# A change to a kernel

A Trainium2 kernel in raw Bass. Each change is traced through the code before it is run; then its result is given, and at the end why.

## The inputs

From the reference program:

~~~python
D_MODEL = 1024
BATCH = 1
SEQ = 2048
DEPTH = 1
GRID_W = 64
CTX_LEN = 256
N_BRANCH = 4
BR_W = D_MODEL // 4
HEAD_DIM = 64
N_HEADS = BR_W // HEAD_DIM
CHUNK = 128
NA_ROWS = 8
NA_COLS = 16
LORA_W = 64
LORA_A = 64
RW_IN = 3 * BR_W + LORA_W + LORA_A
POOL_WINDOWS = (2, 4, 8, 16)
EPS = 1e-6
GN_EPS = 64e-5
IN_COLS = 10 * BR_W + RW_IN + N_BRANCH * D_MODEL
SEGMENTS = (("gm_u", BR_W), ("gm_v", BR_W), ("gm_g", BR_W),
            ("na_q", BR_W), ("na_k", BR_W), ("na_v", BR_W), ("na_g", BR_W),
            ("rw_in", RW_IN), ("rw_g", BR_W),
            ("pl_p", BR_W), ("pl_g", BR_W),
            ("merge", N_BRANCH * D_MODEL))
kernel_name = "hybrid_gmlp_natten_rwkv7_pool_dit"
_drawn_inputs = setup_inputs
def setup_inputs(seed: int = 0) -> dict:
    key = jax.random.key(seed)
    ks = jax.random.split(key, 32)
    f32 = jnp.float32
    def nrm(k, shape, s):
        return jax.random.normal(k, shape, f32) * s
    L, D, H, N = DEPTH, D_MODEL, N_HEADS, HEAD_DIM
    return {
        "x": nrm(ks[0], (BATCH, SEQ, D), 1.0),
        "c": nrm(ks[1], (BATCH, D), 1.0),
        "ctx": nrm(ks[2], (BATCH, CTX_LEN, D), 1.0),
        "c_ctx": nrm(ks[3], (D,), 1.0),
        "ada_w": nrm(ks[4], (L, D, 3 * D), 0.5 * D ** -0.5),
        "ada_b": nrm(ks[5], (L, 3 * D), 0.02),
        "norm_g": 1.0 + nrm(ks[6], (L, D), 0.05),
        "w_in": nrm(ks[7], (L, D, IN_COLS), D ** -0.5),
        "gm_ln_g": 1.0 + nrm(ks[8], (L, H, N), 0.05),
        "gm_ln_b": nrm(ks[9], (L, H, N), 0.02),
        "gm_ws": nrm(ks[10], (L, H, CHUNK, CHUNK), CHUNK ** -0.5),
        "gm_bs": 1.0 + nrm(ks[11], (L, H, CHUNK), 0.05),
        "na_rpb": nrm(ks[12], (L, H, 2 * NA_ROWS - 1, 2 * NA_COLS - 1), 0.1),
        "rw_mu": jax.random.uniform(ks[13], (L, RW_IN), f32, 0.0, 1.0),
        "rw_w0": jax.random.uniform(ks[14], (L, 2, BR_W), f32, -6.0, -1.0),
        "rw_w2": nrm(ks[15], (L, 2, LORA_W, BR_W), 0.1),
        "rw_a0": nrm(ks[16], (L, 2, BR_W), 0.1),
        "rw_a2": nrm(ks[17], (L, 2, LORA_A, BR_W), 0.1),
        "rw_kk": 0.85 + nrm(ks[18], (L, BR_W), 0.05),
        "rw_ka": 1.0 + nrm(ks[19], (L, BR_W), 0.05),
        "rw_rk": nrm(ks[20], (L, H, N), 0.1),
        "rw_gn_g": 1.0 + nrm(ks[21], (L, BR_W), 0.05),
        "rw_gn_b": nrm(ks[22], (L, BR_W), 0.02),
        "pl_w": nrm(ks[23], (L, H, N, N), N ** -0.5),
        "pl_scale": 1.0 + nrm(ks[24], (L, BR_W), 0.1),
        "w_br": nrm(ks[25], (L, N_BRANCH, BR_W, D), BR_W ** -0.5),
        "w_out": nrm(ks[26], (L, D, D), D ** -0.5),
        "final_g": 1.0 + nrm(ks[27], (D,), 0.05),
    }
def setup_inputs(seed=0):
    import zlib
    import numpy as np
    out = dict(_drawn_inputs(seed))
    spreads = {}
    factors = {'ctx': 3.475,
     'c_ctx': 2.74,
     'ada_b': 3.502,
     'norm_g': 3.258,
     'gm_ln_g': 22.473,
     'gm_ln_b': 50.59,
     'gm_bs': 21.47,
     'na_rpb': 200.0,
     'rw_w2': 6.31,
     'rw_a0': 8.0,
     'rw_kk': 199.707,
     'rw_ka': 4.63,
     'rw_gn_g': 51.897,
     'rw_gn_b': 200.0,
     'pl_scale': 16.559}
    for name, (base, spread) in spreads.items():
        noise = np.random.default_rng([zlib.crc32(name.encode()), seed]).standard_normal(out[name].shape)
        drawn = base * np.exp(spread * noise) if base else spread * noise
        out[name] = __import__('jax').numpy.asarray(drawn.astype(out[name].dtype))
    for name, factor in factors.items():
        out[name] = (out[name] * factor).astype(out[name].dtype)
    return out
~~~

## The kernel

This version passes the check below. Parts that the changes do not touch are left out, as marked.

~~~python
import numpy as np
import concourse.bass as bass
from concourse import mybir
from contextlib import ExitStack
F32 = mybir.dt.float32
F32R = mybir.dt.float32r
ALU = mybir.AluOpType
ACT = mybir.ActivationFunctionType
AX = mybir.AxisListType
P = 128
D = 1024
KT = D // P
CTX = 256
SEQ = 2048
NT = CTX + SEQ
BLK = 512
# ... lines 17 to 22 left out
Z_CTX, Z_LAT = 1, CTX + 2
# ... lines 24 to 27 left out
def hinted_loop(nc, eng, first, end):
    return nc.Fori(first, end, engines=bass.OrderedEngineSet([eng.engine]), hint_back_edge=True)
class Signal:
    def __init__(self, ctx, nc, name):
        self.sem = ctx.enter_context(nc.semaphore(name))
# ... lines 33 to 41 left out
def front_stage(nc, t, s):
    HALF = SEQ // 2
    NTURN, SINGLE, LAST = 30, 13, 59
# ... lines 45 to 51 stand in the diff
    with ExitStack() as ctx:
        sb = lambda name, shape, dt=F32: ctx.enter_context(nc.sbuf_tensor(name, shape, dt))
        sem = lambda name: ctx.enter_context(nc.semaphore(name))
# ... lines 55 to 57 left out
        hh, hl = sb("h_hi", [P, 7, 4, BLK], F32R), sb("h_lo", [P, 7, 4, BLK], F32R)
        wh, wl = sb("w_hi", [P, 7, 4, P], F32R), sb("w_lo", [P, 7, 4, P], F32R)
        raw = sb("w_raw", [P, 4, 4, P])
        zs = sb("z_slots", [P, 4, BLK])
        with ExitStack() as early:
            st = early.enter_context(nc.sbuf_tensor("h_stage", [P, KT, HALF], F32))
        craw = sb("h_ctx", [P, KT, CTX])
        ch, cl = sb("h_ctx_hi", [P, 3, 4, CTX], F32R), sb("h_ctx_lo", [P, 3, 4, CTX], F32R)
# ... lines 66 to 73 stand in the diff
        by_block = ps[:, 1, :].rearrange("p (m j q) -> p j m q", m=4, q=32)
        c_in, small_in, silu_c, ones_ready, ident_ready = (sem(n) for n in ("c_in", "mod_small_in", "silu_c_set", "ones_ready", "ident_ready"))
        ada_in, sc_zero, mod_ps, rows_set, mod_turned, mod_set = ([sem(f"ada_in{j}") for j in range(4)], sem("sc_zero"), sem("mod_products"),
                                                                  sem("mod_rows_set"), sem("mod_turned"), sem("mod_set"))
        step = Signal(ctx, nc, "mod_step")
        x_in, row_in = [sem(f"x_in{i}") for i in range(4)], sem("late_rows_in")
# ... lines 80 to 86 stand in the diff
        ev, gated, c_ev = sem("evicted"), sem("gates_done"), sem("ctx_evicted")
        stored = [sem(n) for n in ("z_11_stored", "z_21_stored", "z_22_stored", "z_12_stored")]
        c_stored, zero_set, zero_out = [sem("ctx_0_stored"), sem("ctx_1_stored")], sem("zero_cols_set"), sem("zero_cols_out")
        s["front_semaphores"] = range(c_in.num, zero_out.num + 1)
        block = ctx.enter_context(nc.Block())
        V, A, T, G = nc.vector, nc.scalar, nc.tensor, nc.gpsimd
        x_rows = t["x"].rearrange("a (n p) d -> p (a n) d", p=P)
        ctx_rows = t["ctx"].rearrange("a (n p) d -> p (a n) d", p=P)
# ... lines 95 to 100 stand in the diff
        def _(sp):
            def load_raw(q, at):
                k = slice(0, 4) if q in (A11, A21) else slice(4, 8)
                sp.dma_start(raw[:, q, :, :], w_cols[:, k, bass.ds(at + (P if q in (A21, A22) else 0), P)]).then_inc(raw_in[q], 16)
            def reload(q, turn, at):
                sp.wait_ge(w_lo, turn * 7 + (7 + {A11: 4, A21: 5, A22: 6, A12: 7}[q]))
                load_raw(q, at)
            def store(q, col, half, n, gates):
                at = (half * 2 + (1 if q in (Z22, Z12) else 0)) * BLK
# ... lines 110 to 147 stand in the diff
                    reload(q, turn, at)
                sp.wait_ge(ev, turn * 7 + 7)
                store(Z11, 2 * SINGLE, half, turn, False)
                store(Z12, 2 * SINGLE, half, turn, False)
                sp.sem_inc(stored[Z21], 16)
                sp.sem_inc(stored[Z22], 16)
# ... lines 154 to 158 left out
            for i in range(4):
                sp.dma_start(x0[:, 2 * i:2 * i + 2, :], x_rows[:, 2 * i:2 * i + 2, :]).then_inc(x_in[i], 16)
            w = t["ada_w"].rearrange("l (k p) n -> p (l k) n", p=P)
            for j in range(4):
                sp.dma_start(ada[:, 2 * j:2 * j + 2, :], w[:, 2 * j:2 * j + 2, 0:2 * D]).then_inc(ada_in[j], 16)
                if j == 1:
                    for q in (A11, A12, A21, A22):
                        load_raw(q, 0)
            for q in (A11, A21, A22, A12):
                reload(q, -1, 2 * P)
            sp.wait_ge(zero_set, 1)
# ... lines 170 to 190 stand in the diff
                turn_of(1, n, n * 2, n * 2 + 4, c=n - 4)
            turn_of(1, 6, 12, 16)
            with hinted_loop(nc, sp, 7, 11) as n:
# ... lines 194 to 197 left out
            with hinted_loop(nc, sp, 14, 28) as n:
                turn_of(1, n, n * 2 - 28, n * 2 + 3, gates=8)
            turn_of(1, 28, 28, None, gates=8)
            turn_of(1, 29, 30, None, gates=8)
            for q in range(4):
                sp.wait_ge(stored[q], 16 * 2 * NTURN)
            for i in range(2):
                sp.wait_ge(c_stored[i], 16 * 6)
            sp.wait_ge(zero_out, 48)
        @block.gpsimd
        def _(pool):
            G.memset(s["ones"][:], 1.0).then_inc(ones_ready, 1)
# ... lines 210 to 227 stand in the diff
                A.activation(junk, x, ACT.Square, accum_out=ss[:, at:at + 1]).then_inc(sq_done, 1)
                act.wait_ge(sq_done, n + 1)
# ... lines 230 to 239 stand in the diff
                    last = A.activation(to(k), ps[:, 4 + k // 4, (k % 4) * P:(k % 4 + 1) * P], ACT.Identity,
                                        bias=s["mod"][:, v, k:k + 1], scale=s["gscale"][:, v, k:k + 1])
                last.then_inc(mod_a, 1)
            def copy_turned(m):
                act.wait_ge(turned, m + 1)
                A.copy(st[:, 4:8, m * P:(m + 1) * P], ps[:, 5 if m % 2 == 0 else 3, :].rearrange("p (k t) -> p k t", k=4)).then_inc(copied_a, 1)
            def modulate_first(j):
                for k in range(4, 8):
                    cols = st[:, k, j * BLK:(j + 1) * BLK]
                    last = A.activation(cols, cols, ACT.Identity, bias=s["mod"][:, 0, k:k + 1], scale=s["gscale"][:, 0, k:k + 1])
                last.then_inc(mod_a, 1)
            def split_w(turn, i):
                q = W_SOURCE[i]
                if not is_turn(turn, 0):
                    act.wait_ge(p_done, turn * 7 + (i - 6))
                if i in (0, 2, 5):
                    act.wait_ge(raw_in[q], turn * 16 + 16)
                else:
                    act.wait_ge(w_sum, turn * 4 + {1: 2, 3: 4, 4: 4, 6: 4}[i])
                A.copy(wh[:, i, :, :], raw[:, q, :, :]).then_inc(w_hi, 1)
            def split_h(half, o):
# ... lines 261 to 270 stand in the diff
                    A.activation(zs[:, q, :], zs[:, q, :], ACT.Sigmoid).then_inc(gated, 1)
            def ctx_out(turn, c, i):
                act.wait_ge(p_done, turn * 7 + (3, 6)[i])
                if not is_turn(c, 0):
                    act.wait_ge(c_stored[i], c * 16)
                A.copy(zc[:, i, :], ps[:, 3 + i, 0:CTX]).then_inc(c_ev, 1)
# ... lines 277 to 280 left out
            for m in range(NX):
                if m % 2 == 0:
                    act.wait_ge(x_in[m // 2], 16)
                mean_square(m, x0[:, m, :], m)
                if m >= 1:
                    copy_turned(m - 1)
            copy_turned(NX - 1)
# ... lines 288 to 290 left out
            A.copy(rows, ps[:, 0, :]).then_inc(rows_set, 1)
            act.wait_ge(mod_set, 1)
            act.wait_ge(copied_a, NX)
# ... lines 294 to 300 stand in the diff
            with hinted_loop(nc, act, 1, 9) as n:
                late_rows(n + (NX - 1))
                split_w(n + 1, 0)
                normalise(n + (NX - 1))
                split_w(n + 1, 1)
                split_w(n + 1, 2)
                modulate(n + (NX - 1), lambda k: st[:, k, bass.ds(n * P - P, P)], 0)
                for i in range(3, 7):
                    split_w(n + 1, i)
            with hinted_loop(nc, act, 9, 14) as n:
                for i in range(7):
                    split_w(n + 1, i)
            with hinted_loop(nc, act, 14, 29) as n:
                for i in range(7):
                    split_w(n + 1, i)
                gates(n)
# ... lines 317 to 331 stand in the diff
            for c in range(2):
                n = 2 * NX + c
# ... lines 334 to 338 left out
                if c == 0:
                    act.wait_ge(h_lo, 14)
# ... lines 341 to 343 left out
            act.wait_ge(mod_a, 2 + NX + 2)
            for i in range(2):
                A.copy(ch[:, i, :, :], craw[:, 4 * i:4 * i + 4, :]).then_inc(c_hi, 1)
# ... lines 347 to 349 left out
            A.copy(ch[:, 2, :, :], craw[:, 0:4, :]).then_inc(c_hi, 1)
# ... lines 351 to 367 left out
            with hinted_loop(nc, act, 14, 29) as n:
                for i in range(7):
                    split_w(n + 31, i)
                gates(n + 30)
            gates(LAST)
        @block.vector
        def _(dve):
            def recip(n, at):
                dve.wait_ge(rms_done, n + 1)
                V.reciprocal(rs[:, at:at + 1], rt[:, at:at + 1]).then_inc(rs_done, 1)
            def normalise(m):
                recip(m, m)
                dve.wait_ge(rs_done, m + 1)
                V.tensor_scalar(x0[:, m, :], x0[:, m, :], rs[:, m:m + 1], None, ALU.mult).then_inc(x_normed, 1)
            def copy_turned(m):
                dve.wait_ge(turned, m + 1)
                V.tensor_copy(st[:, 0:4, m * P:(m + 1) * P], ps[:, 4 if m % 2 == 0 else 2, :].rearrange("p (k t) -> p k t", k=4)).then_inc(copied_v, 1)
            def modulate_first(j):
                for k in range(4):
                    cols = st[:, k, j * BLK:(j + 1) * BLK]
# ... lines 388 to 395 stand in the diff
                    dve.wait_ge(raw_in[A22], turn * 16 + 16)
                    V.tensor_tensor(raw[:, A21, :, :], raw[:, A21, :, :], raw[:, A22, :, :], ALU.add).then_inc(w_sum, 1)
                elif n == 1:
                    dve.wait_ge(w_sum, turn * 4 + 1)
                    V.tensor_tensor(raw[:, A11, :, :], raw[:, A21, :, :], raw[:, A11, :, :], ALU.subtract).then_inc(w_sum, 1)
                elif n == 2:
                    V.tensor_tensor(raw[:, A12, :, :], raw[:, A12, :, :], raw[:, A11, :, :], ALU.subtract).then_inc(w_sum, 1)
                else:
                    V.tensor_tensor(raw[:, A11, :, :], raw[:, A22, :, :], raw[:, A11, :, :], ALU.subtract).then_inc(w_sum, 1)
            def split_w(turn, i):
                dve.wait_ge(w_hi, turn * 7 + (i + 1))
                V.tensor_tensor(wl[:, i, :, :], raw[:, W_SOURCE[i], :, :], wh[:, i, :, :].bitcast(F32), ALU.subtract).then_inc(w_lo, 1)
            def evict(turn, n):
                q = {2: Z11, 4: Z22, 5: Z21, 6: Z12}.get(n)
                to = part[:, {0: 0, 1: 1, 3: 2}[n], :] if q is None else zs[:, q, :]
                dve.wait_ge(p_done, turn * 7 + (n + 1))
                if q is not None and not is_turn(turn, 0):
                    dve.wait_ge(stored[q], turn * 16)
                if n == 0 and not is_turn(turn, 0):
                    dve.wait_ge(ev, turn * 7 - 1)
                if n in (0, 2):
                    V.tensor_copy(to, ps[:, 0, :]).then_inc(ev, 1)
                    return
                if n in (1, 4):
                    dve.wait_ge(ev, turn * 7 + n)
                V.tensor_tensor(to, ps[:, BANK[n], :], part[:, {1: 0, 3: 0, 4: 2, 5: 0, 6: 1}[n], :], ALU.add).then_inc(ev, 1)
            def turn_of(turn, x=None):
                if x is not None:
                    recip(*x)
                evict(turn, 0)
                evict(turn, 1)
                split_w(turn + 1, 0)
                sum_w(turn + 1, 0)
                sum_w(turn + 1, 1)
                evict(turn, 2)
                split_w(turn + 1, 1)
                split_w(turn + 1, 2)
                sum_w(turn + 1, 2)
                evict(turn, 3)
                sum_w(turn + 1, 3)
                split_w(turn + 1, 3)
                evict(turn, 4)
                split_w(turn + 1, 4)
                evict(turn, 5)
                split_w(turn + 1, 5)
                evict(turn, 6)
                split_w(turn + 1, 6)
            def single(half):
# ... lines 444 to 446 left out
                V.tensor_copy(part[:, 0, :], ps[:, 0, :]).then_inc(ev, 1)
# ... lines 448 to 454 left out
                V.tensor_copy(zs[:, Z11, :], ps[:, 0, :]).then_inc(ev, 2)
                dve.wait_ge(ev, turn * 7 + 1)
                V.tensor_tensor(zs[:, Z12, :], ps[:, 2, :], part[:, 0, :], ALU.add).then_inc(ev, 4)
# ... lines 458 to 487 left out
            for v in range(2):
                step.mark(V.tensor_tensor(s["mod"][:, v, 0:16].rearrange("p (j m) -> p j m", m=4), by_block[:, :, :, v],
                                          bias[:].rearrange("p (j m) -> p j m", m=4), ALU.add))
            dve.wait_ge(step.sem, step.n)
            for v in range(2):
                last = V.scalar_tensor_tensor(s["gscale"][:, v, :], s["mod"][:, v, KT:2 * KT], 1.0, ng[:], ALU.add, ALU.mult)
            last.then_inc(mod_set, 1)
            dve.wait_ge(mod_set, 1)
            dve.wait_ge(copied_v, NX)
            modulate_first(0)
            modulate_first(1)
            q11, q12, q21, q22 = quarter(0, 0), quarter(0, 1), quarter(1, 0), quarter(1, 1)
            dve.wait_ge(mod_a, 1)
            dve.wait_ge(mod_v, 2)
            V.tensor_tensor(q12, q22, q12, ALU.subtract).then_inc(t_v, 1)
            split_h(0, B11)
            dve.wait_ge(t_v, 1)
# ... lines 505 to 558 stand in the diff
            evict(30, 6)
            for i in range(3, 7):
                split_w(31, i)
            turn_of(31, (2 * NX, 8))
            turn_of(32, (2 * NX + 1, 8))
            def split_ctx(i):
                dve.wait_ge(c_hi, i + 1)
                V.tensor_tensor(cl[:, i, :, :], craw[:, 4 * (i % 2):4 * (i % 2) + 4, :], ch[:, i, :, :].bitcast(F32), ALU.subtract).then_inc(c_lo, 1)
            split_ctx(0)
            split_ctx(1)
            V.tensor_tensor(craw[:, 0:4, :], craw[:, 4:8, :], craw[:, 0:4, :], ALU.subtract).then_inc(c_sum, 1)
            turn_of(33)
            split_ctx(2)
            with hinted_loop(nc, dve, 34, 43) as n:
# ... lines 573 to 576 left out
            for n in range(7):
                evict(LAST, n)
        @block.tensor
        def _(pe):
            def turn_rows(n, x, bank):
                pe.wait_ge(x_normed, n + 1)
                for k in range(KT):
                    last = T.transpose(ps[:, bank + k // 4, (k % 4) * P:(k % 4 + 1) * P], x[:, k * P:(k + 1) * P], s["ident"][:])
                last.then_inc(turned, 1)
# ... lines 586 to 588 left out
                    T.matmul(out, wh[:, i, k, :], lo[:, o, k, :], start=False, stop=False, skip_group_check=not first)
                    last = T.matmul(out, wl[:, i, k, :], hi[:, o, k, :], start=False, stop=(k == 3), skip_group_check=not first)
                return last
# ... lines 592 to 598 stand in the diff
                    pe.wait_ge(ev, turn * 7 - 1)
                if i == 4 and not is_turn(turn, 0):
                    pe.wait_ge(ev, turn * 7)
                if i in (2, 3, 5, 6):
                    pe.wait_ge(ev, turn * 7 + {2: 1, 3: 2, 5: 4, 6: 5}[i])
                last = mm(ps[:, BANK[i], :], i, hh, hl, i, STARTS[i])
                if c is not None and i in (0, 2, 4, 5):
                    if i == 0:
                        pe.wait_ge(c_lo, 3)
                    if i in (0, 4) and not is_turn(c, 0):
                        pe.wait_ge(c_ev, c * 2 + (-1 if i == 0 else 0))
                    last = mm(ps[:, 3 if i < 4 else 4, 0:CTX], i, ch, cl, {0: 0, 2: 1, 4: 0, 5: 2}[i], i in (0, 4))
                last.then_inc(p_done, 1)
            def turn_of(turn, fresh=None, c=None, x=None):
                product(turn, 0, fresh, c)
# ... lines 614 to 620 stand in the diff
                turn = half * NTURN + SINGLE
                pe.wait_ge(w_lo, turn * 7 + 7)
                pe.wait_ge(ev, turn * 7)
                mm(ps[:, 2, :], 0, hh, hl, T1, True)
                mm(ps[:, 0, :], 0, hh, hl, B11, True).then_inc(p_done, 2)
                mm(ps[:, 2, :], 2, hh, hl, B22, False)
                pe.wait_ge(ev, turn * 7 + 1)
                mm(ps[:, 0, :], 2, hh, hl, B21, False).then_inc(p_done, 5)
            pe.wait_ge(ident_ready, 1)
            for m in range(NX):
# ... lines 631 to 633 left out
                turn_rows(m, x0[:, m, :], 4 if m % 2 == 0 else 2)
# ... lines 635 to 667 left out
class Results:
    def __init__(self, ctx, nc, name, results):
        self.sem = ctx.enter_context(nc.semaphore(name))
# ... lines 671 to 690 left out
def recurrence_local_stage(nc, t, s, chain):
    with ExitStack() as ctx:
        sb = lambda name, shape, dt=F32: ctx.enter_context(nc.sbuf_tensor(name, shape, dt))
        sem = lambda name: ctx.enter_context(nc.semaphore(name))
# ... lines 695 to 708 left out
        XZ, G = sb("inv_and_t", [P, 2, 2, 2, 2, CH]), sb("inv_g", [P, 2, 2, 2, CH])
# ... lines 710 to 760 left out
        def _(sp):
            def load(n):
# ... lines 763 to 766 left out
                sp.dma_start(zin[:], t["zT"][T_RW:T_RG, :, bass.ds(c0, RB + 2)].rearrange("k p t -> p k t")).then_inc(z_in, 16)
# ... lines 768 to 778 left out
            def turn(n, more):
                for d in range(2):
# ... lines 781 to 783 left out
                    sp.dma_start(t["gT"][d, :, :, bass.ds(n * RB, RB)].rearrange("m p t -> p m t"), gst[:]).then_inc(g_stored, 16)
                    main_a.after(sp, n, f"Y1.{d}")
                    sp.dma_start(t["yT"][d, :, :, bass.ds(n * RB, RB)].rearrange("m p t -> p m t"), yst[:]).then_inc(y_stored, 16)
                    if d == 0:
                        prep_v.after(sp, n, "bonus")
                        sp.dma_start(t["bonusT"][:, :, bass.ds(n * RB, RB)].rearrange("m p t -> p m t"), bst[:]).then_inc(b_stored, 16)
# ... lines 790 to 799 left out
        def _(pool):
            def neighbours(n):
# ... lines 802 to 804 left out
                nc.gpsimd.tensor_tensor(nbr[:], zin[:, :, 0:RB], zin[:, :, 2:RB + 2], ALU.add).then_inc(nbr_set, 1)
            def prologue():
# ... lines 807 to 809 left out
                for v, b in enumerate(LEVELS):
                    n = CH // (2 * b)
                    view = lambda m: m.rearrange("p (n h b) -> p n h b", h=2, b=b)
                    for d in range(2):
                        for h in range(2):
                            rows = slice(h * CH, (h + 1) * CH)
# ... lines 816 to 820 left out
                for h in range(2):
                    rows = slice(h * CH, (h + 1) * CH)
# ... lines 823 to 841 left out
        V, A, T = nc.vector, nc.scalar, nc.tensor
# ... lines 843 to 897 left out
                own(V.scalar_tensor_tensor(AR[:, d, 0, :, :], kk[:], -1.0, EX[:], ALU.mult, ALU.mult), "A")
# ... lines 899 to 1061 left out
        def _(pe):
# ... lines 1063 to 1085 left out
            def unit(n, d, nxt):
# ... lines 1087 to 1114 left out
                def turn_rows(v):
                    if v == 1:
                        if d:
                            main_a.after(pe, n, "V.0")
                        else:
                            prep_a.after(pe, n, "knorm")
                    else:
                        main_a.after(pe, n, f"Bt0.{d}" if v == 2 else f"Bt1.{d}" if v == 3 else f"Kt.{d}")
                    if v < 3:
                        tok = slice((v - 1) * P, v * P)
                        for p in range(2):
                            T.transpose(ps[:, 7, p * P:(p + 1) * P], AR[:, d, 0, p, tok], s["ident"][:])
                        for p in range(2):
                            last = T.transpose(ps[:, 7, 256 + p * P:256 + (p + 1) * P], Bh[:, d, p, tok], s["ident"][:])
                    else:
                        for g in range(2):
                            for p in range(2):
                                src = Kh[:, d, p, g * P:(g + 1) * P] if v == 3 else zf[:, 4 + p, g * P:(g + 1) * P]
                                last = T.transpose(ps[:, 7, g * 256 + p * P:g * 256 + (p + 1) * P], src, s["ident"][:])
                    done(last, f"T{v}.")
# ... lines 1135 to 1221 left out
        chain = {"P": ctx.enter_context(nc.sbuf_tensor("chunk_p", [P, 2, NC_ALL, 2, CH], F32)),
                 "Q": ctx.enter_context(nc.sbuf_tensor("chunk_q", [P, 2, NC_ALL, 2, CH], F32)),
                 "tot": ctx.enter_context(nc.sbuf_tensor("chunk_decay", [P, 2, NC_ALL, 2], F32))}
        recurrence_local_stage(nc, t, s, chain)
        recurrence_chain_stage(nc, t, s, chain)
def recurrence_chain_stage(nc, t, s, chain):
    with ExitStack() as ctx:
        sb = lambda name, shape, dt=F32: ctx.enter_context(nc.sbuf_tensor(name, shape, dt))
        sem = lambda name: ctx.enter_context(nc.semaphore(name))
        CL, CC, NCK = SEQ // CH, CTX // CH, BLK // P
        CHAIN_STEPS = (NC_ALL - 2) // NB
        S = sb("states", [P, CL + 1, 2, 2, CH])
# ... lines 1234 to 1258 left out
        V, A, T = nc.vector, nc.scalar, nc.tensor
        half = lambda h: slice(h * CH, (h + 1) * CH)
        z = lambda a, c: t["zT"][a:a + 2, :, c].rearrange("m p t -> p m t")
        @block.sync
        def _(sp):
# ... lines 1264 to 1268 left out
            def load_rw(b):
# ... lines 1270 to 1275 left out
                sp.dma_start(rg[:, par, :, :], z(T_RG, slice(Z_LAT + b * BLK, Z_LAT + (b + 1) * BLK))).then_inc(y_in[par], 16)
# ... lines 1277 to 1295 left out
            for b in range(NB):
                vec_r.after(sp, b, "mg")
                sp.dma_start(t["branchT"][0:2, :, b * BLK:(b + 1) * BLK].rearrange("m p t -> p m t"), gout[:]).then_inc(gm_stored, 16)
# ... lines 1299 to 1305 left out
            for b in range(NB):
                sp.wait_ge(out_ready, b + 1)
                sp.dma_start(t["branchT"][4:6, :, b * BLK:(b + 1) * BLK].rearrange("m p t -> p m t"), gout[:]).then_inc(stored, 16)
# ... lines 1309 to 1402 left out
        def _(act):
            act.wait_ge(wt_ps, 1)
            A.copy(wt[:], ps[:, 4, :].rearrange("p (g t) -> p g t", g=4)).then_inc(wt_set, 1)
# ... lines 1406 to 1424 left out
        def _(dve):
            own = lambda ins: step.step(dve, ins)
            def chain_steps(b, *parts):
                for q in parts:
                    i = 1 + b * CHAIN_STEPS + q
                    for d in range(2):
                        dve.wait_ge(p_done, 2 * (i - 1) + d + 1)
                        for p in range(2):
                            V.scalar_tensor_tensor(state(d, p, i + 1), ps[:, 6 + d, p * CH:(p + 1) * CH],
                                                   chain["tot"][:, d, chunk(d, i), p:p + 1], chain["Q"][:, d, chunk(d, i), p, :],
                                                   ALU.mult, ALU.add).then_inc(s_done, 1)
# ... lines 1436 to 1442 left out
            for b in range(NB):
# ... lines 1444 to 1474 left out
                if b == 2:
                    dve.wait_ge(gate_ps, 2)
                    dve.wait_ge(gate_row, 1)
                    V.tensor_tensor(grow[:], ps[:, 2, 0:2 * P], grow[:], ALU.add).then_inc(gate_row, 1)
# ... lines 1479 to 1487 left out
            for b in range(NB):
# ... lines 1489 to 1492 left out
                for p in range(2):
                    V.tensor_tensor(dev[:, p, :], ps[:, p, :], y0[:, p, :], ALU.add).then_inc(o_ready, 1)
# ... lines 1495 to 1513 left out
def attention_stage(nc, t, s):
# ... lines 1515 to 1517 left out
    with ExitStack() as ctx:
        sb = lambda name, shape, dt=F32: ctx.enter_context(nc.sbuf_tensor(name, shape, dt))
        sem = lambda name: ctx.enter_context(nc.semaphore(name))
# ... lines 1521 to 1528 left out
        on = sb("o_rows", [P, P])
# ... lines 1530 to 1551 left out
        V, A, T = nc.vector, nc.scalar, nc.tensor
        half = lambda h: slice(h * CH, (h + 1) * CH)
# ... lines 1554 to 1563 left out
        def _(sp):
            lat = slice(Z_LAT, Z_LAT + SEQ)
            z = lambda a, c: t["zT"][a:a + 2, :, c].rearrange("m p t -> p m t")
            sp.dma_start(v[:, :, 0:CTX], z(T_V, slice(Z_CTX, Z_CTX + CTX))).then_inc(loads["v"], 16)
            sp.dma_start(v[:, :, CTX:NT], z(T_V, lat)).then_inc(loads["v"], 16)
# ... lines 1569 to 1573 left out
            sp.dma_start(k[:, :, 0:CTX], z(T_K, slice(Z_CTX, Z_CTX + CTX))).then_inc(loads["k"], 16)
            sp.dma_start(k[:, :, CTX:NT], z(T_K, lat)).then_inc(loads["k"], 16)
            sp.dma_start(q[:], z(T_Q, lat)).then_inc(loads["q"], 16)
            for p in range(2):
                for h in range(2):
                    sp.dma_start(ng[half(p), side(p, h), :], t["zT"][T_NG + p, half(h), lat]).then_inc(loads["g"], 16)
            sp.dma_start(pp[:, EDGE:EDGE + SEQ], t["zT"][T_PP, :, lat]).then_inc(pool_in, 16)
# ... lines 1581 to 1587 left out
            sp.dma_start(pp[:, EDGE:EDGE + SEQ], t["zT"][T_PP + 1, :, lat]).then_inc(pool_in, 16)
# ... lines 1589 to 1597 left out
        def _(pool):
# ... lines 1599 to 1627 left out
            G = nc.gpsimd
# ... lines 1629 to 1649 left out
        def _(act):
            for n in range(17):
# ... lines 1652 to 1654 left out
                A.copy(dst, ps[:, n % 4, 0:w * BR].rearrange("p (a c) -> p a c", c=BR)).then_inc(v_copied, 1)
            act.wait_ge(loads["q"], 16)
            for cols in (slice(0, BLK), slice(BLK, SEQ)):
                A.activation(q[:, :, cols], q[:, :, cols], ACT.Copy, scale=CH ** -0.5).then_inc(q_scaled, 1)
# ... lines 1659 to 1727 left out
        def _(pe):
# ... lines 1729 to 1739 left out
            def scores(r):
                start = place(r)[0]
                pe.wait_ge(q_scaled, 1 if (r + 1) * GRID <= BLK else 2)
# ... lines 1743 to 1760 left out
            def values(r):
# ... lines 1762 to 1766 left out
                for p in range(2):
                    for j in range(6):
                        rows = ve[:, j - 4, :] if j >= 4 else vo[:, start // 2 + j, :] if odd else ve[:, 2 + start // 2 + j, :]
# ... lines 1770 to 1793 left out
def merge_stage(nc, t, s):
    with ExitStack() as ctx:
        sb = lambda name, shape, dt=F32: ctx.enter_context(nc.sbuf_tensor(name, shape, dt))
        sem = lambda name: ctx.enter_context(nc.semaphore(name))
# ... lines 1798 to 1807 left out
        V, A, T = nc.vector, nc.scalar, nc.tensor
# ... lines 1809 to 1821 left out
        def _(sp):
            def load_w(j):
                sp.dma_start(w_raw[:].rearrange("p i k n -> p (i k) n"), w_brs[:, :, bass.ds(j * P, P)]).then_inc(w_loaded, 16)
# ... lines 1825 to 1832 left out
            def column(j, par, m):
# ... lines 1834 to 1836 left out
                for i in range(2 if is_int(j, KT - 1) else 4):
                    at = j + (8 * (i + 2) if i < 2 else 8 * (i - 2) + 1)
                    sp.wait_ge(gated, j * 4 + (i + 1))
                    sp.dma_start(gate[:, i % 2, :], t["gatesT"][bass.ds(at, 1), :, :].rearrange("a p t -> p (a t)")).then_inc(gate_in[i % 2], 16)
                sp.wait_ge(y_added, j * 4 + 4)
                sp.dma_start(t["mergedT"][bass.ds(j, 1), :, :].rearrange("a p t -> p (a t)"), y[:, par, :]).then_inc(y_stored[par], 16)
# ... lines 1843 to 1846 left out
        def _(pool):
            for n in range(0, NR, 2):
                m, cols = piece(n)
                pool.wait_ge(raw_hi, n + 1)
                nc.gpsimd.tensor_tensor(b_lo[:, m, cols], raw[:, n % 4, :], b_hi[:, m, cols].bitcast(F32), ALU.subtract).then_inc(raw_lo[n % 2], 1)
        @block.scalar
        def _(act):
            def split_w(j, par, m):
                if is_int(j, 0):
                    act.wait_ge(w_loaded, 16)
                    A.copy(w_hi[:, 0, :, :, :], w_raw[:]).then_inc(w_hi_ready, 1)
                    for n in range(NR):
                        i, cols = piece(n)
                        act.wait_ge(raw_in[n % 4], 16 * (n // 4) + 16)
                        A.copy(b_hi[:, i, cols], raw[:, n % 4, :]).then_inc(raw_hi, 1)
                    return
                act.wait_ge(w_loaded, j * 16 + 16)
                if not is_int(j, 1):
                    act.wait_ge(proj_ps, j * 4 - 4)
                A.copy(w_hi[:, par, :, :, :], w_raw[:]).then_inc(w_hi_ready, 1)
            over_columns(act, split_w)
        @block.vector
        def _(dve):
            def split_w(j, par):
                dve.wait_ge(w_hi_ready, j + 1)
                V.tensor_tensor(w_lo[:, par, :, :, :], w_raw[:], w_hi[:, par, :, :, :].bitcast(F32), ALU.subtract).then_inc(w_lo_ready, 1)
            def column(j, par, m):
                for i in range(4):
# ... lines 1875 to 1884 left out
                    if i:
                        V.tensor_tensor(y[:, par, :], y[:, par, :], prod[:], ALU.add).then_inc(y_added, 1)
# ... lines 1887 to 1891 left out
            for n in range(1, NR, 2):
                i, cols = piece(n)
                dve.wait_ge(raw_hi, n + 1)
                V.tensor_tensor(b_lo[:, i, cols], raw[:, n % 4, :], b_hi[:, i, cols].bitcast(F32), ALU.subtract).then_inc(raw_lo[n % 2], 1)
# ... lines 1896 to 1915 left out
def output_stage(nc, t, s):
    with ExitStack() as ctx:
        sb = lambda name, shape, dt=F32: ctx.enter_context(nc.sbuf_tensor(name, shape, dt))
        sem = lambda name: ctx.enter_context(nc.semaphore(name))
# ... lines 1920 to 1923 left out
        xr = sb("x_res", [P, 2, D])
# ... lines 1925 to 1927 left out
        ss, rt, rs = sb("out_ss", [P, 2]), sb("out_rt", [P, 2]), sb("out_rs", [P, 2])
# ... lines 1929 to 1940 left out
        V, A, T = nc.vector, nc.scalar, nc.tensor
        NTT = SEQ // P
        x_rows = t["x"].rearrange("a (n p) d -> (a n) p d", p=P)
# ... lines 1944 to 1951 left out
        def _(sp):
            w = t["w_out"].rearrange("l (k p) n -> (l k) p n", p=P)
            sp.dma_start(fg[:], t["final_g"].rearrange("(a d) -> a d", a=1).to_broadcast([P, D])).then_inc(fg_in, 16)
            def load(n, par, m):
                if not isinstance(n, int):
                    sp.wait_ge(y_l, n - 1)
                sp.dma_start(yr[:, par, :, :], t["mergedT"][:, :, bass.ds(n * P, P)].rearrange("k p t -> p k t")).then_inc(y_in[par], 16)
                if not isinstance(n, int):
                    sp.wait_ge(stored[par], m * 16)
                sp.dma_start(xr[:, par, :], x_rows[bass.ds(n, 1), :, :].rearrange("a p d -> p (a d)")).then_inc(x_in[par], 16)
# ... lines 1962 to 1972 left out
        def _(pool):
            def split(n, par, m):
                pool.wait_ge(y_h, n + 1)
                nc.gpsimd.tensor_tensor(yl[:, par, :, :], yr[:, par, :, :], yh[:, par, :, :].bitcast(F32), ALU.subtract).then_inc(y_l, 1)
                if isinstance(n, int) and n == 0:
                    for k in range(KT):
                        pool.wait_ge(wo_h, k + 1)
                        nc.gpsimd.tensor_tensor(wo_lo[:, k, :], wo_raw[:, k % 4, :], wo_hi[:, k, :].bitcast(F32), ALU.subtract).then_inc(wo_l, 1)
# ... lines 1981 to 2078 left out
~~~

## The check

Each version is built for the chip and then run in the instruction-level simulator with its race detector on. The run must end, and the outputs must be finite and agree with the reference within bounds. A version can fail by a data race, a semaphore race, a deadlock, NaN or inf, wrong values, a read of memory that it has not written, or a refusal by the build. The simulator fills memory that was never written with NaN and refuses most reads of bytes that still belong to an earlier tile.

## Change 1, to the kernel above

~~~diff
--- before.py
+++ after.py
@@ -45,7 +45,7 @@
     A11, A12, A21, A22 = range(4)
     Z11, Z21, Z22, Z12 = range(4)
     B11, T2, B21, T3, T1, T4, B22 = range(7)
-    BUILT = {B11: 1, B21: 2, T2: 3, T3: 4, T1: 5, T4: 6, B22: 7}
+    BUILT = ({B11: 1, B21: 2, T2: 3, T3: 4, T4: 5, T1: 6, B22: 7}, {B11: 8, T2: 9, B21: 10, T3: 11, T1: 12, T4: 13, B22: 14})
     BANK = (0, 1, 0, 1, 2, 1, 2)
     STARTS = (True, True, False, False, True, False, False)
     NX = 8
@@ -66,8 +66,9 @@
         xr = sb("x_rows", [P, 4, D])
         ss, rt, rs = sb("sum_sq", [P, 9]), sb("rms", [P, 9]), sb("rstd", [P, 9])
         cc, sc, bias, ng, zero = sb("cc", [P, 2, KT]), zs[:, 0, 0:KT * 32].rearrange("p (k m) -> p k m", k=KT), sb("ada_bias", [P, 16]), sb("norm_g_cols", [P, KT]), sb("zero_cols", [P, 8])
-        zc = xr[:, 3, 0:2 * CTX].rearrange("p (c t) -> p c t", c=2)
-        part = xr[:, 1:3, :].rearrange("p a (b t) -> p (a b) t", t=BLK)
+        part = xr[:, 0:2, :].rearrange("p a (b t) -> p (a b) t", t=BLK)
+        zc = part[:, 3, :].rearrange("p (c t) -> p c t", c=2)
+        late, t2 = xr[:, 2, :], xr[:, 2:4, :].rearrange("p a (b t) -> p (a b) t", t=BLK)
         rows = zs[:, 1, :]
         ps = ctx.enter_context(nc.psum_tensor("proj_ps", [P, 8, BLK], F32))
         junk = ps[:, 6:8, :].rearrange("p b c -> p (b c)")
@@ -80,7 +81,7 @@
         sq_done, rms_done, rs_done, x_normed, turned = (sem(n) for n in ("sq_done", "rms_done", "rs_done", "x_normed", "turned"))
         copied_v, copied_a = sem("turned_copied_by_vector"), sem("turned_copied_by_scalar")
         mod_v, mod_a = sem("modulated_by_vector"), sem("modulated_by_scalar")
-        t_v, t_p, h_hi, h_lo = sem("h_sums_by_vector"), sem("h_sums_by_pool"), sem("h_hi_ready"), sem("h_lo_ready")
+        t_v, h_hi, h_lo = sem("h_sums"), sem("h_hi_ready"), sem("h_lo_ready")
         c_hi, c_sum, c_lo = sem("ctx_hi_ready"), sem("ctx_sum_ready"), sem("ctx_lo_ready")
         raw_in = [sem(n) for n in ("w_11_in", "w_12_in", "w_21_in", "w_22_in")]
         w_sum, w_hi, w_lo, p_done = sem("w_sums"), sem("w_hi_ready"), sem("w_lo_ready"), sem("products_done")
@@ -95,6 +96,7 @@
         w_cols = t["w_in"].rearrange("l (k p) n -> p (l k) n", p=P)
         quarter = lambda i, j: st[:, 4 * i:4 * i + 4, j * BLK:(j + 1) * BLK]
         SOURCE = {B11: (0, 0), T2: (0, 0), T1: (0, 0), T3: (0, 1), B21: (1, 0), T4: (1, 0), B22: (1, 1)}
+        h_of = lambda half, o: t2 if half and o == T2 else quarter(*SOURCE[o])
         W_SOURCE = (A11, A11, A12, A11, A21, A22, A12)
         is_turn = lambda turn, *of: isinstance(turn, int) and turn in of
         @block.sync
@@ -110,38 +112,48 @@
                 to = t["gatesT"][:, :, at:at + BLK] if gates else t["zT"][:, :, Z_LAT + at:Z_LAT + at + BLK]
                 to = to[(1 if q in (Z21, Z22) else 0):, :, :][bass.ds(col, 1), :, :]
                 sp.dma_start(to.rearrange("a p t -> p (a t)"), zs[:, q, :]).then_inc(stored[q], 16)
-            def turn_of(half, n, col, after, c=None, gates=None, x=False):
+            def turn_of(half, n, col, after, c=None, gates=None, rows=None):
                 turn = n + half * NTURN
                 def ready(k):
                     if gates is None:
                         sp.wait_ge(ev, turn * 7 + (3, 6, 5, 7)[k])
                     else:
                         sp.wait_ge(gated, n * 4 + (gates + (1, 3, 2, 4)[k]))
-                ready(Z11)
-                store(Z11, col, half, turn, gates is not None)
-                if c is not None:
-                    sp.wait_ge(c_ev, c * 2 + 1)
-                    sp.dma_start(t["zT"][bass.ds(col, 1), :, Z_CTX:Z_CTX + CTX].rearrange("a p t -> p (a t)"), zc[:, 0, :]).then_inc(c_stored[0], 16)
-                if x:
-                    sp.wait_ge(turned, n + NX)
-                    sp.dma_start(xr[:, 0, :], x_rows[:, bass.ds(n + NX, 1), :].rearrange("p a d -> p (a d)")).then_inc(row_in, 16)
-                if after is not None:
-                    reload(A11, turn, after * P)
-                ready(Z22)
-                store(Z22, col, half, turn, gates is not None)
-                if after is not None:
-                    reload(A21, turn, after * P)
-                ready(Z21)
-                store(Z21, col, half, turn, gates is not None)
-                if c is not None:
-                    sp.wait_ge(c_ev, c * 2 + 2)
-                    sp.dma_start(t["zT"][bass.ds(col + 1, 1), :, Z_CTX:Z_CTX + CTX].rearrange("a p t -> p (a t)"), zc[:, 1, :]).then_inc(c_stored[1], 16)
-                if after is not None:
-                    reload(A22, turn, after * P)
-                ready(Z12)
-                store(Z12, col, half, turn, gates is not None)
-                if after is not None:
-                    reload(A12, turn, after * P)
+                def out(q):
+                    ready(q)
+                    store(q, col, half, turn, gates is not None)
+                def again(q):
+                    if after is not None:
+                        reload(q, turn, after * P)
+                def ctx_out(i):
+                    if c is not None:
+                        sp.wait_ge(c_ev, c * 2 + (i + 1))
+                        sp.dma_start(t["zT"][bass.ds(col + i, 1), :, Z_CTX:Z_CTX + CTX].rearrange("a p t -> p (a t)"), zc[:, i, :]).then_inc(c_stored[i], 16)
+                if gates is not None:
+                    for q in (A11, A21, A22, A12):
+                        again(q)
+                    for q in (Z11, Z22, Z21, Z12):
+                        out(q)
+                    return
+                out(Z11)
+                ctx_out(0)
+                if rows is not None:
+                    rows()
+                again(A11)
+                out(Z22)
+                again(A21)
+                out(Z21)
+                ctx_out(1)
+                again(A22)
+                out(Z12)
+                again(A12)
+            def later_rows(n):
+                sp.wait_ge(turned, n + NX)
+                sp.dma_start(late, x_rows[:, bass.ds(n + NX, 1), :].rearrange("p a d -> p (a d)")).then_inc(row_in, 16)
+            def context_rows(i):
+                sp.wait_ge(turned, 2 * NX + i)
+                sp.wait_ge(t_v, 8)
+                sp.dma_start(late, ctx_rows[:, i, :]).then_inc(row_in, 16)
             def single(half, after):
                 turn = SINGLE + half * NTURN
                 for q, at in ((A11, after * P), (A21, after * P), (A22, after * P), (A12, after * P)):
@@ -170,21 +182,17 @@
             for at in (0, Z_CTX + CTX, ZPAD - 1):
                 sp.dma_start(t["zT"][T_RW:T_RG, :, at:at + 1].rearrange("m p t -> p m t"), zero[:, 0:T_RG - T_RW].rearrange("p (m t) -> p m t", t=1)).then_inc(zero_out, 16)
             with hinted_loop(nc, sp, 0, 8) as n:
-                turn_of(0, n, n * 2, n * 2 + 4, x=True)
+                turn_of(0, n, n * 2, n * 2 + 4, rows=lambda: later_rows(n))
             with hinted_loop(nc, sp, 8, 12) as n:
                 turn_of(0, n, n * 2, n * 2 + 4)
             turn_of(0, 12, 24, 27)
             single(0, 29)
             with hinted_loop(nc, sp, 14, 28) as n:
                 turn_of(0, n, n * 2 - 28, n * 2 + 3, gates=-56)
-            sp.wait_ge(turned, 2 * NX)
-            sp.dma_start(xr[:, 0, :], ctx_rows[:, 0, :]).then_inc(row_in, 16)
             turn_of(0, 28, 28, 0, gates=-56)
             turn_of(0, 29, 30, 2, gates=-56)
-            turn_of(1, 0, 0, 4)
-            turn_of(1, 1, 2, 6)
-            sp.wait_ge(turned, 2 * NX + 1)
-            sp.dma_start(xr[:, 0, :], ctx_rows[:, 1, :]).then_inc(row_in, 16)
+            turn_of(1, 0, 0, 4, rows=lambda: context_rows(0))
+            turn_of(1, 1, 2, 6, rows=lambda: context_rows(1))
             with hinted_loop(nc, sp, 2, 4) as n:
                 turn_of(1, n, n * 2, n * 2 + 4)
             with hinted_loop(nc, sp, 4, 6) as n:
@@ -210,18 +218,6 @@
             pool.wait_ge(ones_ready, 1)
             G.affine_select(out=s["ident"][:], in_=s["ones"][:], compare_op=ALU.is_equal, fill=0.0,
                             base=0, pattern=[[-1, P]], channel_multiplier=1).then_inc(ident_ready, 1)
-            q11, q12, q21, q22 = quarter(0, 0), quarter(0, 1), quarter(1, 0), quarter(1, 1)
-            pool.wait_ge(mod_a, 2 + NX)
-            G.tensor_tensor(q12, q22, q12, ALU.subtract).then_inc(t_p, 1)
-            pool.wait_ge(h_lo, 7 + BUILT[B11])
-            pool.wait_ge(t_p, 1)
-            G.tensor_tensor(q11, q12, q11, ALU.add).then_inc(t_p, 1)
-            pool.wait_ge(h_lo, 7 + BUILT[B21])
-            pool.wait_ge(t_p, 2)
-            G.tensor_tensor(q21, q21, q11, ALU.subtract).then_inc(t_p, 1)
-            pool.wait_ge(h_lo, 7 + BUILT[T2])
-            pool.wait_ge(t_p, 3)
-            G.tensor_tensor(q11, q22, q11, ALU.subtract).then_inc(t_p, 1)
         @block.scalar
         def _(act):
             def mean_square(n, x, at):
@@ -230,10 +226,10 @@
                 A.activation(rt[:, at:at + 1], ss[:, at:at + 1], ACT.Sqrt, bias=s["eps"][:], scale=1.0 / D).then_inc(rms_done, 1)
             def late_rows(n):
                 act.wait_ge(row_in, n * 16 - (NX - 1) * 16)
-                mean_square(n, xr[:, 0, :], 8)
+                mean_square(n, late, 8)
             def normalise(n):
                 act.wait_ge(rs_done, n + 1)
-                A.activation(xr[:, 0, :], xr[:, 0, :], ACT.Copy, scale=rs[:, 8:9]).then_inc(x_normed, 1)
+                A.activation(late, late, ACT.Copy, scale=rs[:, 8:9]).then_inc(x_normed, 1)
             def modulate(n, to, v):
                 act.wait_ge(turned, n + 1)
                 for k in range(KT):
@@ -261,10 +257,10 @@
                 if half:
                     act.wait_ge(p_done, (NTURN - 1) * 7 + o + 1)
                 if half:
-                    act.wait_ge(*{B11: (mod_a, 2 + NX), B21: (mod_a, 2 + NX), T2: (t_p, 2), T3: (t_p, 2), T1: (t_p, 4), T4: (t_p, 4), B22: (t_p, 4)}[o])
+                    act.wait_ge(*{B11: (mod_a, 2 + NX), B21: (mod_a, 2 + NX), T2: (t_v, 6), T3: (t_v, 6), T1: (t_v, 7), T4: (t_v, 8), B22: (mod_a, 2 + NX)}[o])
                 else:
-                    act.wait_ge(*{B11: (mod_v, 1), B21: (mod_a, 2), T2: (t_v, 2), T3: (t_v, 2), T1: (t_v, 4), T4: (t_v, 4), B22: (mod_a, 2)}[o])
-                A.copy(hh[:, o, :, :], quarter(*SOURCE[o])).then_inc(h_hi, 1)
+                    act.wait_ge(*{B11: (mod_v, 1), B21: (mod_a, 2), T2: (t_v, 2), T3: (t_v, 2), T1: (t_v, 4), T4: (t_v, 3), B22: (mod_a, 2)}[o])
+                A.copy(hh[:, o, :, :], h_of(half, o)).then_inc(h_hi, 1)
             def gates(turn):
                 for q, n in ((Z11, 3), (Z22, 5), (Z21, 6), (Z12, 7)):
                     act.wait_ge(ev, turn * 7 + n)
@@ -294,7 +290,7 @@
             modulate_first(1)
             split_h(0, B11)
             modulate_first(0)
-            for o in (B21, T2, T3, T1, T4, B22):
+            for o in (B21, T2, T3, T4, T1, B22):
                 split_h(0, o)
             for i in range(7):
                 split_w(1, i)
@@ -317,15 +313,16 @@
             split_h(1, B11)
             split_w(30, 0)
             split_w(30, 1)
+            split_h(1, T2)
+            split_w(30, 2)
             split_h(1, B21)
-            split_w(30, 2)
             split_w(30, 3)
             split_w(30, 4)
-            split_h(1, T2)
+            split_h(1, T3)
             split_w(30, 5)
+            gates(29)
             split_w(30, 6)
-            gates(29)
-            for o in (T3, T1, T4, B22):
+            for o in (T1, T4, B22):
                 split_h(1, o)
             for i in range(7):
                 split_w(31, i)
@@ -388,8 +385,8 @@
                     last = V.tensor_scalar(cols, cols, s["gscale"][:, 0, k:k + 1], s["mod"][:, 0, k:k + 1], ALU.mult, ALU.add)
                 last.then_inc(mod_v, 1)
             def split_h(half, o):
-                dve.wait_ge(h_hi, 7 * half + BUILT[o])
-                V.tensor_tensor(hl[:, o, :, :], quarter(*SOURCE[o]), hh[:, o, :, :].bitcast(F32), ALU.subtract).then_inc(h_lo, 1)
+                dve.wait_ge(h_hi, BUILT[half][o])
+                V.tensor_tensor(hl[:, o, :, :], h_of(half, o), hh[:, o, :, :].bitcast(F32), ALU.subtract).then_inc(h_lo, 1)
             def sum_w(turn, n):
                 if n == 0:
                     dve.wait_ge(raw_in[A21], turn * 16 + 16)
@@ -505,54 +502,94 @@
             V.tensor_tensor(q11, q12, q11, ALU.add).then_inc(t_v, 1)
             split_h(0, B21)
             split_h(0, T2)
+            evict(0, 0)
             V.tensor_tensor(q21, q21, q11, ALU.subtract).then_inc(t_v, 1)
             split_h(0, T3)
+            evict(0, 1)
             V.tensor_tensor(q11, q22, q11, ALU.subtract).then_inc(t_v, 1)
-            for o in (T1, T4, B22):
-                split_h(0, o)
-            turn_of(0)
+            evict(0, 2)
+            split_h(0, T4)
+            split_h(0, T1)
+            evict(0, 3)
+            split_h(0, B22)
+            split_w(1, 0)
+            sum_w(1, 0)
+            evict(0, 4)
+            sum_w(1, 1)
+            split_w(1, 1)
+            evict(0, 5)
+            split_w(1, 2)
+            sum_w(1, 2)
+            sum_w(1, 3)
+            evict(0, 6)
+            for i in range(3, 7):
+                split_w(1, i)
             with hinted_loop(nc, dve, 1, 9) as n:
                 turn_of(n, (n + (NX - 1), 8))
             with hinted_loop(nc, dve, 9, 13) as n:
                 turn_of(n)
             single(0)
-            with hinted_loop(nc, dve, 14, 29) as n:
+            with hinted_loop(nc, dve, 14, 28) as n:
                 turn_of(n)
+            evict(28, 0)
+            evict(28, 1)
+            split_w(29, 0)
+            sum_w(29, 0)
+            sum_w(29, 1)
+            evict(28, 2)
+            split_w(29, 1)
+            split_w(29, 2)
+            sum_w(29, 2)
+            evict(28, 3)
+            sum_w(29, 3)
+            split_w(29, 3)
+            evict(28, 4)
+            dve.wait_ge(mod_a, 2 + NX)
+            V.tensor_tensor(q12, q22, q12, ALU.subtract).then_inc(t_v, 1)
+            split_w(29, 4)
+            evict(28, 5)
+            split_w(29, 5)
+            evict(28, 6)
+            split_w(29, 6)
+            dve.wait_ge(t_v, 5)
+            V.tensor_tensor(t2, q12, q11, ALU.add).then_inc(t_v, 1)
             evict(29, 0)
             evict(29, 1)
             split_h(1, B11)
             evict(29, 2)
             split_w(30, 0)
             sum_w(30, 0)
+            sum_w(30, 1)
             evict(29, 3)
-            sum_w(30, 1)
             split_w(30, 1)
+            split_h(1, T2)
             evict(29, 4)
-            split_h(1, B21)
-            evict(29, 5)
             split_w(30, 2)
             sum_w(30, 2)
             sum_w(30, 3)
+            evict(29, 5)
+            split_h(1, B21)
             evict(29, 6)
             split_w(30, 3)
             split_w(30, 4)
-            split_h(1, T2)
+            split_h(1, T3)
+            evict(30, 0)
+            V.tensor_tensor(q11, q22, t2, ALU.subtract).then_inc(t_v, 1)
+            evict(30, 1)
             split_w(30, 5)
             split_w(30, 6)
-            split_h(1, T3)
-            evict(30, 0)
             split_h(1, T1)
-            evict(30, 1)
+            evict(30, 2)
+            V.tensor_tensor(q21, q21, t2, ALU.subtract).then_inc(t_v, 1)
+            evict(30, 3)
             split_h(1, T4)
-            evict(30, 2)
-            evict(30, 3)
             split_h(1, B22)
+            evict(30, 4)
             split_w(31, 0)
             sum_w(31, 0)
-            evict(30, 4)
             sum_w(31, 1)
+            evict(30, 5)
             split_w(31, 1)
-            evict(30, 5)
             split_w(31, 2)
             sum_w(31, 2)
             sum_w(31, 3)
@@ -592,7 +629,7 @@
             def product(turn, i, fresh=None, c=None):
                 pe.wait_ge(w_lo, turn * 7 + (i + 1))
                 if fresh is not None:
-                    pe.wait_ge(h_lo, 7 * fresh + BUILT[i])
+                    pe.wait_ge(h_lo, BUILT[fresh][i])
                 if i == 0 and not is_turn(turn, 0):
                     pe.wait_ge(ev, turn * 7 - 4)
                 if i == 1 and not is_turn(turn, 0):
@@ -614,7 +651,7 @@
                 product(turn, 1, fresh, c)
                 if x is not None:
                     pe.wait_ge(mod_a, x - (NX - 2))
-                    turn_rows(x, xr[:, 0, :], 4)
+                    turn_rows(x, late, 4)
                 for i in range(2, 7):
                     product(turn, i, fresh, c)
             def single(half):
~~~

### Trace

1. Hunks in order.
- `BUILT` becomes a pair, one map per half.
- `part` moves to `xr` rows 0-1, `zc` to `part[:, 3]`, `late` to row 2, `t2` to rows 2-3.
- `t_p` goes; `t_v` counts all sums.
- `h_of` reads `t2` for the second half's T2.
- SP: gate turns reload all four weights before the four stores; context rows load inside turns 30 and 31.
- Pool's four sums are removed.
- ACT: `late` replaces `xr[:, 0, :]`; new `split_h` waits and order.
- DVE: turns 0, 28, 29 and 30 are written out with sums among the evictions.
- PE: `BUILT[fresh][i]`, and `late` for the transposes.

2. Layout. Each `xr` row is 1024 floats. `part` has four slots of 512; evictions use slots 0, 1 and 2, and `zc` needs 2*256 = 512, slot 3. `t2` is [P, 4, 512], the shape of `quarter`. Only `late` and `t2` overlap. `xr` keeps its size, so no space is added.

3. Do the `BUILT` ordinals match issue order? Half 0, ACT: B11, B21, T2, T3, T4, T1, B22, and DVE splits likewise: 1, 2, 3, 4, 5, 6, 7, as in the first map. Half 1 on both: B11, T2, B21, T3, T1, T4, B22 = 8 to 14, as in the second. Closed.

4. Do the `t_v` thresholds match? Half 0: 1 is q12, 2 is q11 (T2), 3 is q21 (T4), 4 is q11 (T1). ACT waits 2 for T2 and T3, 3 for T4, 4 for T1. Half 1: 5 is q12, 6 is t2, 7 is q11 = q22 - t2, 8 is q21 - t2. ACT waits 6, 6, 7, 8. The values equal Pool's old ones: T2 = q12+q11, T4 = q21-T2, T1 = q22-T2. q22 is never summed over, so `mod_a` 2+NX = 10 suffices for B22.

5. Hazards of the sums. Half 0: sum 3 overwrites q21 after `split_h(0, B21)`, whose `h_hi` wait covers ACT's read. It reads sum 2's q11, complete because `split_h(0, T2)` waited on a copy that waited for `t_v` 2. The Trainium skill warns that DVE order alone does not make a read after write safe; this chain supplies the wait. Sum 4 overwrites q11 after T2's copy, covered likewise. T4 and T1 splits wait for ACT copies behind sums 3 and 4.
Half 1: sum 5 follows `dve.wait_ge(mod_a, 2 + NX)`; sum 6 follows `dve.wait_ge(t_v, 5)`. Sum 7 reads t2 after `split_h(1, T2)`, whose ACT copy waited `t_v` 6, and overwrites q11 after B11's copy. Sum 8 follows B21's split. Closed.

6. Does sum 6 overwrite a late row still in use? `mod_a` 10 needs the eighth late row's `modulate(15)`, which waits `turned` 16, so PE has read `late` and ACT's earlier accesses precede. The next load there is `context_rows(0)`, behind `t_v` 8; sum 8 is the last t2 reader, and ACT's t2 copy was awaited by DVE earlier. `context_rows(1)` waits `turned` 17, after PE's context read. Row counts: `late_rows(16)` waits 16*16 - 112 = 144, nine loads: eight plus this one. Closed.

7. Is the stage overwritten early for half 1? ACT's `modulate(8)` needs `turned` 9, hence `rs_done` 9, hence `recip(8)` in DVE turn 1, which follows all seven half-0 splits and `evict(0, 6)`. ACT's own copies come before. `craw` comes after `early` closes and may share `h_stage` bytes; its first context fill is guarded by `act.wait_ge(h_lo, 14)`, the last split, though the lines beside it are left out.

8. Turn 0 by hand, seeking a cycle. `evict(0, 0)` needs product 0 (`h_lo` 1), `evict(0, 1)` product 1 (`h_lo` 3, T2 already split). `evict(0, 2)` needs `h_lo` 2; `evict(0, 3)` `h_lo` 4; `evict(0, 4)` product 4, T1 at 6, split before; `evict(0, 5)` T4 at 5; `evict(0, 6)` B22 at 7, split before `evict(0, 4)`. ACT T4 needs `t_v` 3, after `evict(0, 0)`. ACT `split_w(1, i)` needs `p_done` 1+i, and each DVE split of turn 1 comes where that product is possible: `split_w(1, 2)` needs 3, splits 3 to 6 come after all evictions. SP's A11 reload waits `w_lo` 11, after `evict(0, 6)`, and turn 0 has no `stored` wait. Closed.

9. Gate turns. In turn n SP waits for `w_lo` n*7+11 to n*7+14 before storing turn n. Those come from DVE turn n, whose evictions wait `stored` n*16, that is turn n-1, issued an iteration earlier. ACT's `split_w(n + 1, ...)` precedes `gates(n)` and uses raw loaded in SP turn n-1. No cycle at n = 14, a middle n = 20 or 28.

10. Turns 28-30. Written-out turn 28 has the seven evictions, seven splits and four sums in `turn_of` order. SP turn 29 needs `w_lo` 214 to 217 before its stores. Splits (30, 5) and (30, 6) come after `evict(30, 1)`; evictions (30, 0) and (30, 1) write `part`, without a `stored` wait. Would `split_w(30, 6)` depend on those stores? ACT reaches it after `gates(29)`, which needs `ev` 210, met by `evict(29, 6)`, which needs stores of turn 28 only. So 217 arrives, the stores issue, and `evict(30, 2)` gets `stored[Z11]` 480. ACT half-1 copies wait `p_done` 203+o+1, all turn-29 products; DVE needs T2 only after `evict(29, 3)` and T3 after `evict(29, 6)`. Products 30,2 to 30,6 find `h_lo` 10, 11, 12, 13, 14 set before their evictions. Closed.

11. SP in turn 30: `ready(Z11)` is `ev` 213, then `t_v` 8, which DVE issues right after `evict(30, 2)`. In turn 31 it waits `turned` 17, which PE reaches after product (31, 1) once ACT normalises row 16; that needs `row_in` 144, issued in turn 30, and DVE's `recip` opening turn 31. The raw weights for turn 32 were also requested in turn 30, so this wait does not starve ACT. The exact c loop on ACT is left out.

12. `sum_w` order in the written-out turns: sum 1 always follows split 0, sum 2 follows splits 1 and 2, and sum 3 follows sum 2 and split 1; split 1's wait on `w_hi` reaches `w_sum` 2 before sum 2 reads A11. Evictions 0, 1 and 4 keep their `ev` waits, so `part` is ordered. Banks 0, 1, 2 keep PE's `ev` waits.

13. New operands are SBUF float32 on DVE and ACT, all from partition 0, so the skill's different-quadrant hazard does not arise. Removing Pool's block leaves no printed `t_p` wait.

14. Forecast: the riskiest new access is the context DMA into `late` over `t2`; `sp.wait_ge(t_v, 8)` closes it. No fault stands in the printed lines. The residue is unseen ACT context lines and any unseen use of `xr` row 0. A pass is expected.

Verdict before the run: it passes the check (chance of passing: 87 in 100).

### Result

The version passed the check. It also gave the right result on a Trainium2 chip.

## Why change 1 passed

A near version failed with a data race:

~~~text
RaceCondition: Single-core race (core 0)
WRITE(x_rows) without proper synchronization with prior op READ(x_rows) which is DVE instruction #622, but this WRITE is only synchronized with DVE instructions through #621. The current op is SDMA packets on HWDGE queue of SP (qSPDynamicHW) engines 0,1,2,3,4,5,6,7,8,9,10,11,12,13,14,15 (#270 on engine 0).
Prior Instruction I-2305 : DVE TensorTensor out=[dt.float32@h_stage_set+4096:[[8192, 128], [1024, 4], [1, 512]]] in=[dt.float32@h_stage_set+4096:[[8192, 128], [1024, 4], [1, 512]], dt.float32@x_rows_set+2048:[[4096, 128], [1, 2048]]] op=AluOpType.subtract  update:S[h_sums]++1
[cut]
~~~

From that version to this one:

~~~diff
--- before.py
+++ after.py
@@ -153,5 +153,5 @@
             def context_rows(i):
                 sp.wait_ge(turned, 2 * NX + i)
-                sp.wait_ge(h_lo, BUILT[1][T2])
+                sp.wait_ge(t_v, 8)
                 sp.dma_start(late, ctx_rows[:, i, :]).then_inc(row_in, 16)
             def single(half, after):
~~~

The tightest spot is `xr` rows 2-3. `t2` occupies them, and `late`, row 2, receives the context rows by DMA. `t2` has four readers: ACT's T2 copy, `split_h(1, T2)`, and the sums writing q11 and q21. The last is `V.tensor_tensor(q21, q21, t2, ALU.subtract)`, which raises `t_v` to 8. `sp.wait_ge(t_v, 8)` holds the DMA until it is done, and DVE awaited ACT's copy earlier.

The near version waited for `BUILT[1][T2]`, that is `h_lo` 9. That shows only that T2 was split, not that both sums had read `t2`. The message fits exactly: the prior read is a DVE subtract whose output is `h_stage` at 4096, q21, and whose second input is `x_rows` at 2048, the start of `t2`; it increments `h_sums`, the name of `t_v`. The write comes from SP's queue. Its synchronisation through #621 is likely `ready(Z11)`, `ev` 213, reached by `evict(30, 2)`, which stands just before that sum. #622, the sum, was covered by no wait. The deciding rule, from the message, is that a DMA write must be ordered after every earlier reader of the bytes. The code's `t_v` count names the last one.

The trace in hindsight. The forecast was right. Step 6 decided it: "behind `t_v` 8; sum 8 is the last t2 reader" names the very pair that the near version raced on, and step 14 ranks it as the riskiest access. The recount agrees: `row_in` 144 is nine loads, `BUILT[1]` runs 8 to 14, `w_lo` 214 to 217 gates SP in turn 29, and `ev` 213 opens turn 30.

Step 7 on `craw` and step 11 on ACT's context loop leaned on left-out lines. The simulator pass settles those doubts for the checker, and the chip run gave the right result too. Any unseen use of `xr` row 0 did no harm either.

To carry over. When a DMA reuses a buffer that held an intermediate sum, list every reader of that sum and check that the DMA's wait counts the last one, and that a reader on another engine was awaited before it, as DVE awaited ACT's copy here. A semaphore count that marks only an earlier one of the readers, here the split, is not enough.
